# A change to a kernel

A Trainium2 kernel in raw Bass. Each change is traced through the code before it is run; then its result is given, and at the end why.

## The inputs

From the reference program:

~~~python
D_MODEL = 1024
BATCH = 1
SEQ = 1024
DEPTH = 1
MIX_WIDTH = D_MODEL
HG_HEADS = 4
HG_DK = 128
HG_DV = 128
HG_KEY_WIDTH = HG_HEADS * HG_DK
HG_VAL_WIDTH = HG_HEADS * HG_DV
HG_CHUNK = 64
ATT_HEADS = 8
ATT_KV_HEADS = 2
ATT_GROUP = ATT_HEADS // ATT_KV_HEADS
ATT_HD = 64
ATT_Q_WIDTH = ATT_HEADS * ATT_HD
ATT_KV_WIDTH = ATT_KV_HEADS * ATT_HD
WINDOW = 128
ATT_BLOCK = 128
HG_COLS = 2 * HG_KEY_WIDTH + 2 * HG_VAL_WIDTH
ATT_COLS = ATT_Q_WIDTH + 2 * ATT_KV_WIDTH
IN_COLS = HG_COLS + ATT_COLS
D_FF = 2816
CONV_W = 3
EPS = 1e-6
POOL_WINDOWS = (2, 4, 8, 16)
N_POOL_GROUPS = len(POOL_WINDOWS)
POOL_GROUP_DIM = D_MODEL // 8
POOL_W = N_POOL_GROUPS * POOL_GROUP_DIM
FOX_HEADS = 8
FOX_HEAD_DIM = 64
FOX_W = FOX_HEADS * FOX_HEAD_DIM
Q_BLOCK = 128
OFF_POOL = 0
OFF_Q = OFF_POOL + POOL_W
OFF_K = OFF_Q + FOX_W
OFF_V = OFF_K + FOX_W
OFF_F = OFF_V + FOX_W
OFF_GP = OFF_F + FOX_HEADS
OFF_GF = OFF_GP + D_MODEL
IN_W = OFF_GF + D_MODEL
N_MEM = 256
X_HEADS = 4
def setup_inputs(seed=0):
    out = dict(first_inputs(seed))
    for name, value in second_inputs(seed + 1).items():
        if name != "x":
            out[name + "_2"] = value
    return out
def setup_inputs(seed=0):
    import zlib
    import numpy as np
    out = dict(_drawn_inputs(seed))
    spreads = {}
    factors = {'b_attn': 3.208,
     'hg_norm_w': 4.715,
     'sinks': 8.0,
     'norm_ffn_w': 3.562,
     'conv_b': 4.933,
     'conv_b_2': 8.0}
    for name, (base, spread) in spreads.items():
        noise = np.random.default_rng([zlib.crc32(name.encode()), seed]).standard_normal(out[name].shape)
        drawn = base * np.exp(spread * noise) if base else spread * noise
        out[name] = __import__('jax').numpy.asarray(drawn.astype(out[name].dtype))
    for name, factor in factors.items():
        out[name] = (out[name] * factor).astype(out[name].dtype)
    return out
~~~

## The kernel

This version passes the check below. Parts that the changes do not touch are left out, as marked.

~~~python
from contextlib import ExitStack
import concourse.bass as bass
from concourse import mybir
F32 = mybir.dt.float32
F32R = mybir.dt.float32r
BF16 = mybir.dt.bfloat16
I32 = mybir.dt.int32
U8 = mybir.dt.uint8
ALU = mybir.AluOpType
ACT = mybir.ActivationFunctionType
AX = mybir.AxisListType
P = 128
T = 1024
D = 1024
KT = D // P
HALF = 512
CH = 256
DFF = 2816
FG = DFF // CH
# ... lines 20 to 23 left out
HG = 4
# ... lines 25 to 83 left out
        for slot, _ in chunks:
            used[slot] += iters
    return out
def program(nc, a, out):
# ... lines 88 to 90 left out
        slot = segments[name][1][pos][0]
# ... lines 92 to 101 left out
    with ExitStack() as ctx:
        def sb(name, shape, dt=F32):
            return ctx.enter_context(nc.sbuf_tensor(name, shape, dt))
        def sem(name):
            return ctx.enter_context(nc.semaphore(name))
# ... lines 107 to 112 left out
        XTr, XT = two_names("XT", [P, KT, T])
        UH, UHf = two_names("UH", [P, KT, T])
        UL, ULf = two_names("UL", [P, KT, T])
        raw = [sb(f"raw{s}", [P, 2048]) for s in range(2)]
        WH, WHf = two_names("WH", [P, 7680])
        WL, WLf = two_names("WL", [P, 7680])
# ... lines 119 to 122 left out
        aH, aHf = two_names("aH", [P, 2, T])
        aL, aLf = two_names("aL", [P, 2, T])
# ... lines 125 to 147 left out
        def half(h):
            return slice(h * HALF, (h + 1) * HALF)
# ... lines 150 to 190 left out
        class Stage:
# ... lines 192 to 204 left out
            def after(self, e, back=1):
# ... lines 206 to 227 left out
        class Enter(Stage):
# ... lines 229 to 261 left out
            def scalar(self, act):
                prow = PR.rearrange("p (t n) -> p t n", t=4)
                act.wait_ge(consts_ready, 1)
                for t, names in enumerate(PARAM_ROWS):
                    for name, n in names:
                        _, at, _ = PCOL[name]
                        if name == "conv_w_2a":
                            src = a["conv_w_2"].rearrange("o c (m p) -> (o c m) p", p=P)[0:88]
                        elif name == "conv_w_2b":
                            src = a["conv_w_2"].rearrange("o c (m p) -> (o c m) p", p=P)[88:132]
                        elif name == "conv_w":
                            src = a[name].rearrange("o c (m p) -> (o c m) p", p=P)
                        elif len(a[name].shape) == 1:
                            src = a[name].rearrange("(m p) -> m p", p=P)
                        else:
                            src = a[name].rearrange("o (m p) -> (o m) p", p=P)[0:n]
# ... lines 278 to 354 left out
            def vector(self, dve):
# ... lines 356 to 381 left out
                def low(h):
                    for k in range(KT):
                        dve.wait_ge(*self.hi[h](k + 1))
                        dve.scalar_tensor_tensor(out=UL[:, k, half(h)], in0=PS[:, self.bank(h, k), :], scalar=pc("norm_mix_w", k),
                                                 in1=UH[:, k, half(h)].bitcast(F32), op0=ALU.mult, op1=ALU.subtract).then_inc(self.lo[h].sem, 1)
# ... lines 387 to 414 left out
        class HalfNorm:
            def __init__(self, phases, banks, y=None, residual=None, store=False, on_tensor=(), kept=False):
# ... lines 417 to 420 left out
                n, split = len(phases), kinds[-1] in ("split", "turned")
# ... lines 422 to 532 left out
            def add(self, dve, h, k):
# ... lines 534 to 562 left out
            def high(self, act, h, ks):
                for k in ks:
                    act.wait_ge(*self.u_ready[h](self.u0 + k + 1))
                    act.activation(UH[:, k, half(h)], self.weighted_input(h, k), ACT.Copy).then_inc(self.hi[h].sem, 1)
# ... lines 567 to 570 left out
            def low_weighted(self, dve, h, ks):
                for k in ks:
                    dve.wait_ge(*self.hi[h](k + 1))
                    dve.scalar_tensor_tensor(out=UL[:, k, half(h)], in0=XT[:, k, half(h)], scalar=pc(self.phases[-1][1], k),
                                             in1=UH[:, k, half(h)].bitcast(F32), op0=ALU.mult, op1=ALU.subtract).then_inc(self.lo[h].sem, 1)
            def low(self, dve, h, k):
                dve.wait_ge(*self.hi[h](k + 1))
                dve.tensor_tensor(UL[:, k, half(h)], self.weighted_input(h, k), UH[:, k, half(h)].bitcast(F32),
                                  ALU.subtract).then_inc(self.lo[h].sem, 1)
            def split(self, dve, h, ks):
# ... lines 581 to 583 left out
                for k in ks:
                    if self.kept and k == 0:
                        dve.wait_ge(*self.stored[h](64))
                    if k >= 2:
                        dve.wait_ge(*self.lo[h](k - 1))
# ... lines 589 to 593 left out
        class Join(Stage):
# ... lines 595 to 604 left out
            def tile(self, pe, n):
# ... lines 606 to 611 left out
                if n == 0:
                    pe.wait_ge(*first.lo(1))
# ... lines 614 to 625 left out
            def scalar(self, act):
                norm = self.norm
                act.wait_ge(*self.first.wo_full(16))
                act.wait_ge(*self.first.lo(1))
                for h in range(2):
                    act.dma_start(XT[:, :, half(h)], xres.rearrange("(k p) t -> p k t", p=P)[:, :, half(h)]).then_inc(self.res[h].sem, 16)
                for n in range(2 * KT):
                    h, t = n // KT, n % KT
                    act.wait_ge(*self.free(n + 1))
                    norm.square(act, h, 0, t, XT[:, t, half(h)])
# ... lines 636 to 638 left out
                        norm.rstd(act, 0, 0)
# ... lines 640 to 646 stand in the diff
                    h, t = n // KT, n % KT
# ... lines 648 to 650 left out
                    dve.tensor_tensor(XT[:, t, half(h)], PS[:, n % 4, :], XT[:, t, half(h)], ALU.add).then_inc(self.free.sem, 1)
                    if n >= 1:
                        norm.accumulate(dve, (n - 1) // KT, 0, (n - 1) % KT)
# ... lines 654 to 664 stand in the diff
            SHARED = {"tap": "hgrn_fk", "c1": "hgrn_lnf", "c2": "hgrn_scan", "gate": "hgrn_ex", "prod": "hgrn_mr", "utap": "hgrn_dd", "u1": "hgrn_pl",
                      "u2": "hgrn_pr", "x_sum": "hgrn_e0", "x_hi": "hgrn_q0", "x_low": "hgrn_de", "snap": "hgrn_ke", "w_sum": "hgrn_tk",
                      "w_hi": "hgrn_kc", "w_low": "hgrn_kv", "a_hi": "hgrn_sq", "a_low": "hgrn_ss", "rows_hi": "hgrn_l2", "rows_ready": "hgrn_r2",
# ... lines 668 to 678 stand in the diff
                return counter(self.SHARED.get(what, "ffn_" + what), total)
            def setup(self):
                s, n = self.count, 2 * FG
                self.n = n
                self.g_full, self.u_full, self.head_half = s("g_full", 2), s("u_full", 2), s("head_half", 2)
                self.m_full, self.snap, self.comb = s("m_full", 14 * self.GROUPS), s("snap", 6 * self.GROUPS), s("comb", 6 * self.GROUPS)
# ... lines 685 to 687 left out
                self.strip_loaded = [s(f"strip_loaded{j}", 16 * self.GROUPS) for j in range(2)]
                self.w_sum, self.w_hi, self.w_low = s("w_sum", 8 * self.GROUPS), s("w_hi", 14 * self.GROUPS), s("w_low", 14 * self.GROUPS)
# ... lines 690 to 692 left out
                self.ring_loaded = [s(f"ring_loaded{j}", 16 * len(range(j, self.CHUNKS, self.RING))) for j in range(self.RING)]
# ... lines 694 to 700 stand in the diff
                self.up = [sc(0, T), sc(T, T)]
                self.g = [sc(2 * T, T), sc(3 * T, T)]
            def product(self, c, p):
                return self.m_full(self.order.index((c, p)) + 1)
# ... lines 705 to 718 stand in the diff
                n = self.at(g, f) + 1
                return self.c2(n) if which == 0 else self.u2(n) if self.second else self.prod(n)
            def pair_full(self, act, which, g, f):
                if g == 0:
# ... lines 723 to 734 stand in the diff
                at = self.BASE[c % 2] + j * 4 * P
                return t[:, at:at + 4 * P].rearrange("p (k n) -> p k n", k=4)
# ... lines 737 to 743 stand in the diff
                return self.product(c - 2, self.UNITS[j])
# ... lines 745 to 767 stand in the diff
                    return self.y_full(KT * (n // FG + 1))
# ... lines 769 to 779 left out
            def head(self, pe):
                for h in range(2):
                    for slot, full in ((0, self.g_full), (1, self.u_full)):
# ... lines 783 to 787 left out
                        for k in range(KT):
                            self.norm.beside(pe, h, slot, k)
                            if slot == 0:
                                pe.wait_ge(*self.norm.lo[h](k + 1))
                            half_tiles(pe, H, L, (0, 1), k, KT, h, (4 * slot + h, 4 * slot + 2 + h), full if h else self.head_half if slot else None)
# ... lines 793 to 804 stand in the diff
                    pe.wait_ge(*self.snapped(c, 5))
                elif p == 7:
                    pe.wait_ge(*self.snapped(c, 6))
                elif p == 4:
                    pe.wait_ge(*self.combined(c, 22))
# ... lines 810 to 814 left out
                mm.then_inc(self.m_full.sem, 1)
            def part(self, pe, n, m):
# ... lines 817 to 828 left out
            def parts(self, pe, n, ms):
# ... lines 830 to 832 left out
                for m in ms:
                    if n == 0:
                        pe.wait_ge(*self.pair_read(self.BANK[m] // 4, self.GROUPS, self.BANK[m] // 2 % 2))
# ... lines 836 to 842 left out
            def last_parts(self, pe):
# ... lines 844 to 847 left out
                for m in range(KT):
                    self.part(pe, n, m)
                    self.part(pe, n + 1, m).then_inc(self.y_full.sem, 1)
            def down_first(self, pe):
# ... lines 852 to 862 left out
                self.last_parts(pe)
                pe.wait_ge(*self.y_free(KT + 4))
            def down_second(self, pe):
                self.parts(pe, 0, range(6))
                for m in range(6):
                    self.parts(pe, 1, (m,))
                    self.then.turn(pe, m)
                for m in range(2):
# ... lines 871 to 887 left out
                    self.down_first(pe)
# ... lines 889 to 906 stand in the diff
                def gate_tap(g, f):
                    _, _, w2, b = self.taps(g, f, 0)
                    self.pair_full(act, 0, g, f)
                    if g:
                        act.wait_ge(*self.act_stored(16 * g))
                    act.activation(self.g[f], self.tokens_of(0, f), ACT.Identity, bias=b, scale=w2).then_inc(self.tap.sem, 1)
                def gate(g, f):
                    act.wait_ge(*self.c2(self.at(g, f) + 1))
                    act.activation(self.g[f], self.g[f], ACT.Gelu_apprx_tanh if self.second else ACT.Silu).then_inc(self.gate.sem, 1)
                def up_taps(g):
                    if not self.second:
                        return
                    for f in self.halves(g):
# ... lines 920 to 923 left out
                        act.activation(self.up[f], self.tokens_of(1, f), ACT.Identity, bias=b, scale=w2).then_inc(self.utap.sem, 1)
                def ring_high(n):
                    act.wait_ge(*self.loaded(n))
# ... lines 927 to 956 stand in the diff
                ring_high(1)
# ... lines 958 to 994 left out
                then.high(act, 1, range(KT))
                then.keep(act, 1)
# ... lines 997 to 1019 stand in the diff
                def combine(c, what):
                    def block(b):
                        return PS[:, 4 * (c % 2) + b, :]
# ... lines 1023 to 1038 stand in the diff
                                             op0=ALU.mult, op1=ALU.add).then_inc(s1.sem, 1)
                    dve.wait_ge(*s1(n + 1))
                    dve.scalar_tensor_tensor(out=o[:, 2:T], in0=z[:, 0:T - 2], scalar=w0, in1=o[:, 2:T],
                                             op0=ALU.mult, op1=ALU.add).then_inc(s2.sem, 1)
                def gate(g, f):
                    w0, w1, _, _ = self.taps(g, f, 0)
                    older(self.g[f], self.tokens_of(0, f), w0, w1, self.tap, self.at(g, f), self.c1, self.c2)
                def up_conv(g, f):
                    w0, w1, _, _ = self.taps(g, f, 22)
                    older(self.up[f], self.tokens_of(1, f), w0, w1, self.utap, self.at(g, f), self.u1, self.u2)
                def multiply(g, f):
                    if self.second:
                        dve.wait_ge(*self.u2(self.at(g, f) + 1))
                    else:
# ... lines 1053 to 1123 stand in the diff
                        dve.wait_ge(*self.res[h](32))
                    x = XT[:, m, half(h)]
                    dve.tensor_tensor(x, PS[:, self.BANK[m], :], x, ALU.add).then_inc(self.y_free.sem, 1)
# ... lines 1127 to 1157 left out
                dve.wait_ge(*then.lo[0](KT))
# ... lines 1159 to 1168 left out
                dve.wait_ge(*then.lo[1](KT))
                then.renew(dve, 1, range(KT), sums=False)
            def columns_of(self, i):
                g, which = i // 2 + 1, i % 2
# ... lines 1173 to 1175 left out
            def sync(self, sp):
                down = a["w_down_2" if self.second else "w_down"].rearrange("o (k p) n -> p (o k) n", p=P)
                acts = act_rows.rearrange("(k p) t -> p k t", p=P)
                def load_strip(c):
                    if c < 2:
                        sp.wait_ge(w_ready[c], bases[self.seg + "_head"][c] + 2)
                    else:
                        sp.wait_ge(*self.w_sum(4 * (c - 2) + 4))
                        sp.wait_ge(*self.w_low(7 * (c - 2) + 7))
                    sp.dma_start(raw[c % 2][:].rearrange("p (k n) -> p k n", k=KT), self.columns_of(c)).then_inc(self.strip_loaded[c % 2].sem, 16)
                def load_rows(n):
                    if n < 2:
                        c = 2 * self.GROUPS - 2 + n
                        sp.wait_ge(*self.w_sum(4 * c + 4))
                        sp.wait_ge(*self.w_low(7 * c + 7))
                    else:
                        sp.wait_ge(*self.rows_ready(n - 1))
                    k = 2 * (n % FG)
                    sp.dma_start(raw[n % 2][:].rearrange("p (k n) -> p k n", k=2), down[:, k:k + 2, :]).then_inc(self.rows_loaded[n % 2].sem, 16)
# ... lines 1195 to 1198 left out
                    sp.dma_start(acts[:, 2 * g:2 * g + 2, :], sc(2 * T, 2 * T).rearrange("p (f t) -> p f t", f=2)).then_inc(self.act_stored.sem, 16)
# ... lines 1200 to 1211 stand in the diff
                        sp.wait_ge(*self.act_stored(16 * FG))
                    k = 2 * (n % FG)
                    sp.dma_start(self.ring(ULf, aLf, n), acts[:, k:k + 2, half(n // FG)]).then_inc(self.ring_loaded[n % self.RING].sem, 16)
                def residual(b, h):
# ... lines 1216 to 1227 stand in the diff
                        load_strip(2 * g + 2)
                        store_acts(g)
                        load_strip(2 * g + 3)
                    else:
                        load_rows(0)
                        store_acts(g)
                        load_rows(1)
# ... lines 1235 to 1251 stand in the diff
                    if n + 3 < self.CHUNKS:
                        load_acts(n + 3)
                    if not self.second and 4 <= n < 8:
                        residual(n % 2, n // 2 - 2)
                sp.wait_ge(*self.rows_ready(self.CHUNKS))
            def gpsimd(self, pool):
                def units(c):
# ... lines 1259 to 1293 stand in the diff
                        if j < 4:
# ... lines 1295 to 1307 left out
        class First(Stage):
# ... lines 1309 to 1549 left out
            def scalar(self, act):
# ... lines 1551 to 1614 left out
                def load_rows(dst, src, h, loaded, what):
                    load(dst, src[h * P:(h + 1) * P, :], loaded, what + str(h))
# ... lines 1617 to 1721 left out
                last = HG - 1
# ... lines 1723 to 1742 left out
                def high(u):
                    g, b = u // 8, u % 8
                    act.wait_ge(*self.wo_full(u + 1))
                    act.activation(UH[:, 4 + 2 * g:6 + 2 * g, b * P:(b + 1) * P], PS[:, 6 + u % 2, 0:CH].rearrange("p (t n) -> p t n", t=2),
                                   ACT.Copy).then_inc(self.wo_hi.sem, 1)
# ... lines 1748 to 1769 left out
            def vector(self, dve):
# ... lines 1771 to 1774 left out
                def halves(t, m):
                    v = t.rearrange("p (n h m) -> p n h m", h=2, m=m)
                    return v[:, :, 0, :], v[:, :, 1, :]
# ... lines 1778 to 1907 left out
                def low(u):
                    g, b = u // 8, u % 8
                    dve.wait_ge(*self.wo_hi(u + 1))
                    t = UL[:, 4 + 2 * g:6 + 2 * g, b * P:(b + 1) * P]
                    dve.tensor_tensor(t, PS[:, 6 + u % 2, 0:CH].rearrange("p (t n) -> p t n", t=2),
                                      UH[:, 4 + 2 * g:6 + 2 * g, b * P:(b + 1) * P].bitcast(F32), ALU.subtract).then_inc(self.wo_lo.sem, 1)
# ... lines 1914 to 1932 left out
        class Second(Stage):
# ... lines 1934 to 2136 left out
            def scalar(self, act):
# ... lines 2138 to 2184 left out
                def gate(q):
# ... lines 2186 to 2254 left out
            def high(self, act, gs):
                for g in gs:
                    act.activation(UH[:, g, :], XTf[:, g * T:(g + 1) * T], ACT.Copy).then_inc(self.hi.sem, 1)
# ... lines 2258 to 2337 left out
        class Branches(Stage):
# ... lines 2339 to 2384 left out
            def scalar(self, act):
# ... lines 2386 to 2390 left out
                def high(k):
                    if k % 2 == 0:
                        act.wait_ge(*second.turned_loaded[1 + k // 2](16))
                    act.activation(UH[:, 4 + k, :], (aHf, aLf)[k // 2][:, k % 2, :], ACT.Copy).then_inc(second.hi.sem, 1)
# ... lines 2395 to 2406 left out
            def vector(self, dve):
                second = self.second
                def low(k):
                    dve.wait_ge(*second.hi(4 + k + 1))
                    dve.tensor_tensor(UL[:, 4 + k, :], (aHf, aLf)[k // 2][:, k % 2, :], UH[:, 4 + k, :].bitcast(F32), ALU.subtract).then_inc(second.lo.sem, 1)
# ... lines 2412 to 2427 left out
        class Chain(Stage):
            UNITS = 16
# ... lines 2430 to 2456 left out
            def residual(k, h):
                t = (aHf, aLf)[k // 4][:].rearrange("p a (b n) -> p (a b) n", b=2)
                return t[:, k % 4, :]
            @staticmethod
            def product(k, h):
                return (UHf, ULf)[k // 4][:, 4 + k % 4, half(1)] if h else Chain.residual(k, 0)
# ... lines 2463 to 2468 left out
            def mix_tiles(self, pe):
                norm = self.mixed
                def part(n, ks):
# ... lines 2472 to 2613 left out
            def scalar(self, act):
# ... lines 2615 to 2655 left out
                def high(g):
                    act.wait_ge(*self.o_full(g + 1))
                    act.activation(UH[:, g % 4, half(g // 4)], PS[:, 7, :], ACT.Copy).then_inc(self.o_hi.sem, 1)
# ... lines 2659 to 2700 left out
                joined.high(act, 0, (6,))
                joined.logarithm(act, 1, 0)
                joined.high(act, 0, (7,))
                joined.root(act, 1, 0)
                for j in range(4):
# ... lines 2706 to 2712 stand in the diff
                    dve.tensor_tensor(UL[:, k, half(h)], XT[:, k, half(h)], UH[:, k, half(h)].bitcast(F32), ALU.subtract)\
                       .then_inc(self.m_lo[h].sem, 1)
            def vector(self, dve):
# ... lines 2716 to 2753 left out
                def low(g):
                    dve.wait_ge(*self.o_hi(g + 1))
                    dve.tensor_tensor(UL[:, g % 4, half(g // 4)], PS[:, 7, :], UH[:, g % 4, half(g // 4)].bitcast(F32),
                                      ALU.subtract).then_inc(self.o_lo.sem, 1)
# ... lines 2758 to 2815 left out
                for t, ks in ((4, (0, 1)), (5, (2,)), (6, (3,)), (7, (4,))):
                    joined.split(dve, 0, ks)
# ... lines 2818 to 2824 stand in the diff
                c = counter
# ... lines 2826 to 2833 left out
            def residual(self, b, i):
                return (UHf, ULf)[b // 4][:, 2 * (b % 4) + i, half(0)]
# ... lines 2836 to 2845 left out
            def turned_act_half(self, act, i):
                act.wait_ge(*self.full(i + 1))
                act.activation(self.residual(self.BLOCKS[i], 0), PS[:, 4, :], ACT.Copy).then_inc(self.turned_act.sem, 1)
            def turned_dve_half(self, dve, i):
                dve.wait_ge(*self.full(i + 1))
                dve.tensor_copy(self.residual(self.BLOCKS[i], 1), PS[:, 5, :]).then_inc(self.turned_dve.sem, 1)
# ... lines 2852 to 2866 left out
            def weighted(self, dve, m):
# ... lines 2868 to 2870 left out
                dve.tensor_tensor(XT[:, m // 2, half(m % 2)], PS[:, self.ffn.BANK[m % KT], :], self.w[:, half(m % 2)], ALU.mult).then_inc(self.ffn.y_free.sem, 1)
# ... lines 2872 to 2882 left out
            def store(self, sp):
                for b in range(NBLK):
                    for i, at in enumerate((half(0), half(1)) if b == 7 else (slice(0, T),)):
                        sp.wait_ge(*self.done(b + i + 1))
                        sp.dma_start(out[b * P:(b + 1) * P, at], XT[:, b, at]).then_inc(self.st[(b + i) % 4].sem, 16)
# ... lines 2888 to 2896 left out
        second = Second("second", final)
        second.then = branches = Branches("branches", second)
        mixed = HalfNorm([("post", "mix_post_g_2"), ("turned", "xa_pre_g_2")], ((4, 5), (6, 6)), y=lambda k, h: XT[:, k, half(h)], residual=Chain.residual)
        joined = HalfNorm([("post", "xa_post_g_2"), ("split", "ffn_pre_g_2")], ((6, 4), (5, 7)), y=Chain.product, residual=lambda k, h: XT[:, k, half(h)],
                          kept=True, on_tensor=((0, 1), (1, 1)))
# ... lines 2902 to 2906 left out
        block = ctx.enter_context(nc.Block())
# ... lines 2908 to 2937 left out
        def _(pool):
# ... lines 2939 to 2964 left out
            for seg, (iters, chunks) in segments.items():
                def body(i, first=False):
                    for pos, (slot, src) in enumerate(chunks):
# ... lines 2968 to 2978 left out
                        for j in range(5):
# ... lines 2980 to 2982 left out
                            if j:
                                cols = slice((j - 1) * n, j * n)
                                pool.wait_ge(hi_done[slot], u * 4 + j)
                                low = pool.tensor_tensor(wl[slot][:, cols], raw[slot % 2][:, cols], wh[slot][:, cols].bitcast(F32), ALU.subtract)
# ... lines 2987 to 2997 left out
        def run(e, method, own):
            for stage in stages:
                stage.after(e)
                part = {"tensor": stage.tensor, "scalar": stage.scalar, "vector": stage.vector}[method]
# ... lines 3002 to 3026 left out
~~~

## The check

Each version is built for the chip and then run in the instruction-level simulator with its race detector on. The run must end, and the outputs must be finite and agree with the reference within bounds. A version can fail by a data race, a semaphore race, a deadlock, NaN or inf, wrong values, a read of memory that it has not written, or a refusal by the build. The simulator fills memory that was never written with NaN and refuses most reads of bytes that still belong to an earlier tile. The race detector takes semaphore waits and drains, with what follows from them, as order. Queue order serves between TensorE's matmuls and transposes, except in the row-tile case below; on another engine it does not order a compute instruction's write after an earlier compute instruction's read, whatever the distance. It also counts as data races, when nothing orders them, two engines on one PSUM bank and 32-partition quadrant, reads included; two matmuls from different row tiles of one tiling mode into one bank and quadrant; and two Pool instructions in which different Q7 cores both read or both write the same 16 partitions, the cores being counted from each operand's start partition. A wait on an engine's compute instruction covers its earlier compute instructions. Most reads of SBUF or PSUM bytes last written under another tensor's name are refused, padding included.

## Change 1, to the kernel above

~~~diff
--- before.py
+++ after.py
@@ -640,7 +640,6 @@
                     if n >= KT + 2 and t < 6:
                         norm.high(act, 0, (2 * t - 4, 2 * t - 3))
                 norm.rstd(act, 1, 0)
-                norm.high(act, 1, range(KT))
             def vector(self, dve):
                 norm = self.norm
                 for n in range(2 * KT):
@@ -654,11 +653,9 @@
                     if n >= KT + 2 and t < 6:
                         norm.split(dve, 0, (2 * t - 4, 2 * t - 3))
                 norm.accumulate(dve, 1, 0, KT - 1)
-                norm.split(dve, 1, range(KT))
         class FFN(Stage):
             GROUPS = FG - 1
             CHUNKS = 2 * FG
-            SLOTS = (2, 0, 1)
             RING = 6
             BANK = (2, 3, 0, 1, 6, 7, 4, 5)
             BASE = (4096, 0)
@@ -668,11 +665,14 @@
                       "d_full": "hgrn_n1", "y_full": "hgrn_n2", "y_free": "hgrn_oo", "ring_loaded0": "hgrn_f_loaded",
                       "ring_loaded1": "hgrn_q_loaded", "ring_loaded2": "hgrn_v_loaded", "ring_loaded3": "hgrn_g_loaded"}
             UNITS = (1, 5, 6, 3, 7, 2, 4)
-            SUMS = (5, 6, 3, 7)
-            BLOCK = {1: 2, 6: 2, 7: 2, 4: 2, 5: 1, 3: 1, 2: 0}
+            SUMS = {1: 1, 2: 2, 4: 3, 6: 4}
+            FIRST_TWO = ((0, 1), (0, 5), (0, 2), (1, 1), (1, 5), (1, 2), (0, 6), (1, 6), (0, 7), (1, 7), (0, 4), (0, 3), (1, 4), (1, 3))
+            FIRST_UNITS = (0, 1, 5, 2, 4, 6, 3)
+            BLOCK = {1: 0, 6: 0, 7: 0, 4: 0, 5: 3, 3: 3, 2: 1}
             def __init__(self, name, seg, second, norm, before, then_norm):
                 self.seg, self.second = seg, second
                 self.norm, self.before, self.then = norm, before, then_norm
+                self.SLOTS = (2, 0, 1) if second else (2, 1, 0)
                 self.follows = True
                 super().__init__(name)
             def count(self, what, total):
@@ -694,7 +694,7 @@
                 self.a_hi, self.a_low = s("a_hi", self.CHUNKS), s("a_low", self.CHUNKS)
                 self.d_full, self.y_full, self.y_free = s("d_full", self.CHUNKS - 3), s("y_full", 2 * KT), s("y_free", 2 * KT)
                 self.res = [s(f"res{h}", 32) for h in range(2)]
-                self.order = tuple((c, p) for c in range(2 * self.GROUPS) for p in self.UNITS)
+                self.order = self.FIRST_TWO + tuple((c, p) for c in range(2, 2 * self.GROUPS) for p in self.UNITS)
                 self.snaps = [(c, p) for c, p in self.order if p in (1, 5, 6)]
                 release(self.seg + "_head", 0, self.g_full, 2, 0)
                 release(self.seg + "_head", 1, self.u_full, 2, 0)
@@ -705,14 +705,14 @@
             def snapped(self, c, p):
                 return self.snap(self.snaps.index((c, p)) + 1)
             def snapshot(self, c, p):
-                slot = {1: 0, 5: 1, 6: 2}[p]
+                slot = {1: (0, 2, 0), 5: (1, 3, 1), 6: (0, 2, 2)}[p][min(c, 2)]
                 return sc(4 * T + slot * HALF, HALF)
             def combined(self, c, what):
-                return self.comb(3 * c + (12, 22, 11).index(what) + 1)
+                return self.comb(3 * c + ((11, 22, 21) if c < 2 else (21, 22, 11)).index(what) + 1)
             def tokens_of(self, c, f):
                 return pair(2 * (c % 2) + f)
             def halves(self, g):
-                return (1, 0) if g == 0 else (0, 1)
+                return (0, 1) if g < 2 else (1, 0)
             def at(self, g, f):
                 return 2 * g + self.halves(g).index(f)
             def pair_read(self, which, g, f):
@@ -723,12 +723,12 @@
                     act.wait_ge(*(self.u_full if which else self.g_full)(f + 1))
                 elif f == 0:
                     act.wait_ge(*self.combined(2 * g - 2 + which, 11))
-                    act.wait_ge(*self.combined(2 * g - 2 + which, 12))
+                    act.wait_ge(*self.product(2 * g - 2 + which, 4))
                 else:
-                    act.wait_ge(*self.product(2 * g - 2 + which, 4))
+                    act.wait_ge(*self.combined(2 * g - 2 + which, 21))
                     act.wait_ge(*self.combined(2 * g - 2 + which, 22))
             def unit_order(self, c):
-                return (0, 5, 6, 1, 2, 3, 4) if c == 0 else tuple(range(7))
+                return self.FIRST_UNITS if c < 2 else tuple(range(7))
             def unit(self, c, j):
                 return 7 * c + self.unit_order(c).index(j) + 1
             def operand(self, t, c, j):
@@ -737,7 +737,7 @@
             def operand_raw(self, c, j):
                 src = raw[c % 2][:].rearrange("p (k n) -> p k n", k=KT)
                 p = self.UNITS[j]
-                return src[:, 0:4, 0:P] if p == 1 else src[:, 4:8, 0:P] if p == 2 else src[:, 4:8, P:CH] if p == 4 else self.operand(WLf, c, j)
+                return src[:, 0:4, 0:P] if p == 1 else src[:, 4:8, 0:P] if p == 2 else src[:, 4:8, P:CH] if p == 3 else self.operand(WLf, c, j)
             def operand_free(self, c, j):
                 if c == 1:
                     return self.g_full(2) if j < 4 else self.u_full(2)
@@ -745,23 +745,23 @@
             def product_input(self, p, k):
                 h0, h1 = half(0), half(1)
                 if p == 1:
-                    return UH[:, k, h0], UL[:, k, h0]
+                    return UH[:, k, h1], UL[:, k, h1]
                 if p == 2:
+                    return UH[:, 4 + k, h1], UL[:, 4 + k, h1]
+                if p == 4:
                     return UH[:, 4 + k, h0], UL[:, 4 + k, h0]
-                if p == 3:
-                    return UH[:, 4 + k, h1], UL[:, 4 + k, h1]
                 if p == 5:
                     return aH[:, k // 2, half(k % 2)], aL[:, k // 2, half(k % 2)]
                 if p == 6:
-                    return XTr[:, 4 + k, h1], XTr[:, k, h0]
+                    return UL[:, k, h0], XTr[:, k, h1]
                 if p == 7:
-                    return UH[:, k, h1], XTr[:, k, h1]
-                return UL[:, k, h1], XTr[:, 4 + k, h0]
+                    return UH[:, k, h0], XTr[:, k, h0]
+                return XTr[:, 4 + k, h0], XTr[:, 4 + k, h1]
             def ring(self, t, ta, n):
                 r = n % self.RING
-                if r in (0, 1):
-                    return ta[:, r, :].rearrange("p (k n) -> p k n", k=2)
-                at = {2: 4, 3: 6, 4: 0, 5: 2}[r]
+                if r in (2, 3):
+                    return ta[:, r - 2, :].rearrange("p (k n) -> p k n", k=2)
+                at = {0: 0, 1: 2, 4: 4, 5: 6}[r]
                 return t[:, at:at + 2, half(1)]
             def chunk_done(self, n):
                 if n % FG == FG - 1 or n == self.CHUNKS - 2:
@@ -793,12 +793,12 @@
             def product_of(self, pe, c, p):
                 which, j = c % 2, self.UNITS.index(p)
                 pe.wait_ge(*self.w_low(self.unit(c, j)))
-                if p == 1:
+                if p in (1, 2):
+                    pe.wait_ge(*self.pair_read(which, c // 2, 0))
+                elif p == 5:
                     pe.wait_ge(*self.pair_read(which, c // 2, 1))
-                elif p in (2, 5):
-                    pe.wait_ge(*self.pair_read(which, c // 2, 0))
-                if c == 0 and p in (5, 6, 7, 4):
-                    pe.wait_ge(*self.x_low((5, 6, 7, 4).index(p) + 1))
+                if c == 0 and p in (5, 6, 7, 3):
+                    pe.wait_ge(*self.x_low((5, 6, 7, 3).index(p) + 1))
                 if p == 6:
                     pe.wait_ge(*self.snapped(c, 1))
                 elif p == 3:
@@ -889,18 +889,20 @@
             def scalar(self, act):
                 then, norm = self.then, self.norm
                 def input_high(j, out, src):
-                    act.wait_ge(*self.x_sum((1, 3, 3, 4)[j]))
-                    if j == 2:
-                        act.wait_ge(*self.u_full(2))
+                    act.wait_ge(*self.x_sum((1, 3, 2, 4)[j]))
+                    if j == 3:
+                        act.wait_ge(*self.x_low(1))
                     act.activation(out, src, ACT.Copy).then_inc(self.x_hi.sem, 1)
                 def weight_high(j):
-                    if j in (1, 2, 3, 4):
-                        act.wait_ge(*self.w_sum(j))
-                    elif j == 0:
+                    if j in self.SUMS:
+                        act.wait_ge(*self.w_sum(self.SUMS[j]))
+                    else:
                         act.wait_ge(*self.strip_loaded[0](16))
                     act.activation(self.operand(WH, 0, j), self.operand_raw(0, j), ACT.Copy).then_inc(self.w_hi.sem, 1)
                 def snap(c, p):
-                    if c >= 1 and p == 1:
+                    if (c, p) in ((0, 6), (1, 6)):
+                        act.wait_ge(*self.combined(c, 11))
+                    elif c >= 2 and p == 1:
                         act.wait_ge(*self.comb(3 * c))
                     act.wait_ge(*self.product(c, p))
                     act.activation(self.snapshot(c, p), PS[:, 4 * (c % 2) + self.BLOCK[p], :], ACT.Copy).then_inc(self.snap.sem, 1)
@@ -927,30 +929,39 @@
                     act.activation(self.ring(UH, aH, n), self.ring(ULf, aLf, n), ACT.Copy).then_inc(self.a_hi.sem, 1)
                 def joined(t):
                     return t[:].rearrange("p a (b n) -> p (a b) n", b=2)
-                for j in (0, 5, 6):
+                norm.high(act, 1, range(KT))
+                for j in self.FIRST_UNITS[:2]:
                     weight_high(j)
-                input_high(0, joined(aH), joined(aLf))
-                for j in (1, 2, 3, 4):
+                input_high(0, joined(aH), XT[:, 4:8, half(0)])
+                for j in self.FIRST_UNITS[2:4]:
                     weight_high(j)
-                input_high(1, XTr[:, 4:8, half(1)], XT[:, 0:4, half(0)])
                 for f in self.halves(0):
                     gate_tap(0, f)
+                for j in self.FIRST_UNITS[4:]:
+                    weight_high(j)
                 for f in self.halves(0):
                     gate(0, f)
                 up_taps(0)
-                input_high(2, UH[:, 0:4, half(1)], XT[:, 0:4, half(1)])
-                input_high(3, UL[:, 0:4, half(1)], XT[:, 4:8, half(0)])
+                input_high(1, UL[:, 0:4, half(0)], XT[:, 0:4, half(1)])
+                input_high(2, UH[:, 0:4, half(0)], XT[:, 0:4, half(0)])
+                for c, p in self.snaps[:4]:
+                    snap(c, p)
+                input_high(3, XTr[:, 4:8, half(0)], XT[:, 4:8, half(1)])
+                for c, p in self.snaps[4:6]:
+                    snap(c, p)
+                for f in self.halves(1):
+                    gate_tap(1, f)
                 for g in range(1, FG):
                     c = 2 * g - 2
-                    for p in (1, 5, 6):
-                        snap(c, p)
-                    gate_tap(g, 0)
-                    gate_tap(g, 1)
-                    snap(c + 1, 1)
-                    gate(g, 0)
-                    snap(c + 1, 5)
-                    snap(c + 1, 6)
-                    gate(g, 1)
+                    if g > 1:
+                        for p in (1, 5, 6):
+                            snap(c, p)
+                        for f in self.halves(g):
+                            gate_tap(g, f)
+                        for p in (1, 5, 6):
+                            snap(c + 1, p)
+                    for f in self.halves(g):
+                        gate(g, f)
                     if g < FG - 1:
                         up_taps(g)
                 ring_high(0)
@@ -997,23 +1008,20 @@
             def vector(self, dve):
                 then = self.then
                 lo4, hi4, h0, h1 = slice(0, 4), slice(4, 8), half(0), half(1)
-                def weight_sums(c):
+                def weight_sums(c, which=(5, 6, 7, 4)):
                     src = raw[c % 2][:].rearrange("p (k n) -> p k n", k=KT)
                     a11, a12, a21, a22 = (src[:, 4 * b:4 * b + 4, f * P:(f + 1) * P] for f in range(2) for b in range(2))
-                    s1, s2, s4, s3 = (self.operand(WLf, c, j) for j in (1, 2, 3, 4))
+                    t1, t2, t3, t4 = (self.operand(WLf, c, self.UNITS.index(p)) for p in (5, 6, 7, 4))
                     dve.wait_ge(*self.strip_loaded[c % 2](16 * (c // 2) + 16))
-                    if c == 1:
-                        dve.wait_ge(*self.u_full(2))
-                    elif c:
-                        dve.wait_ge(self.m_full.sem, max(self.product(c - 2, p)[1] for p in self.SUMS))
-                    dve.tensor_tensor(s1, a21, a22, ALU.add).then_inc(self.w_sum.sem, 1)
-                    dve.wait_ge(*self.w_sum(4 * c + 1))
-                    dve.tensor_tensor(s2, s1, a11, ALU.subtract).then_inc(self.w_sum.sem, 1)
-                    dve.wait_ge(*self.w_sum(4 * c + 2))
-                    dve.tensor_tensor(s4, a12, s2, ALU.subtract).then_inc(self.w_sum.sem, 1)
-                    dve.tensor_tensor(s3, a11, a21, ALU.subtract).then_inc(self.w_sum.sem, 1)
-                def input_sum(out, x, y):
-                    dve.tensor_tensor(out, x, y, ALU.subtract).then_inc(self.x_sum.sem, 1)
+                    for p in which:
+                        out, x, y, after = {5: (t1, a21, a11, 0), 6: (t2, a22, t1, 1), 7: (t3, a22, a21, 0), 4: (t4, a12, t2, 2)}[p]
+                        if c:
+                            dve.wait_ge(*self.operand_free(c, self.UNITS.index(p)))
+                        if after:
+                            dve.wait_ge(*self.w_sum(4 * c + after))
+                        dve.tensor_tensor(out, x, y, ALU.subtract).then_inc(self.w_sum.sem, 1)
+                def input_sum(out, x, y, op=ALU.subtract):
+                    dve.tensor_tensor(out, x, y, op).then_inc(self.x_sum.sem, 1)
                 def input_low(j, out, src, hi):
                     dve.wait_ge(*self.x_hi(j + 1))
                     dve.tensor_tensor(out, src, hi.bitcast(F32), ALU.subtract).then_inc(self.x_low.sem, 1)
@@ -1023,16 +1031,16 @@
                     if what == 11:
                         dve.wait_ge(*self.snapped(c, 1))
                         dve.wait_ge(*self.product(c, 2))
-                        dve.tensor_tensor(block(0), block(0), self.snapshot(c, 1), ALU.add).then_inc(self.comb.sem, 1)
-                    elif what == 12:
+                        dve.tensor_tensor(block(1), block(1), self.snapshot(c, 1), ALU.add).then_inc(self.comb.sem, 1)
+                    elif what == 21:
                         dve.wait_ge(*self.snapped(c, 6))
                         dve.wait_ge(*self.product(c, 3))
-                        dve.tensor_tensor(block(1), block(1), self.snapshot(c, 6), ALU.add).then_inc(self.comb.sem, 1)
+                        dve.tensor_tensor(block(3), block(3), self.snapshot(c, 6), ALU.add).then_inc(self.comb.sem, 1)
                     else:
                         dve.wait_ge(*self.pair_read(c % 2, c // 2, 1))
                         dve.wait_ge(*self.snapped(c, 5))
                         dve.wait_ge(*self.product(c, 7))
-                        dve.tensor_tensor(block(3), block(2), self.snapshot(c, 5), ALU.add).then_inc(self.comb.sem, 1)
+                        dve.tensor_tensor(block(2), block(0), self.snapshot(c, 5), ALU.add).then_inc(self.comb.sem, 1)
                 def older(o, z, w0, w1, ready, n, s1, s2):
                     dve.wait_ge(*ready(n + 1))
                     dve.scalar_tensor_tensor(out=o[:, 1:T], in0=z[:, 0:T - 1], scalar=w1, in1=o[:, 1:T],
@@ -1053,71 +1061,74 @@
                         self.pair_full(dve, 1, g, f)
                     dve.wait_ge(*self.gate(self.at(g, f) + 1))
                     dve.tensor_tensor(self.g[f], self.up[f] if self.second else self.tokens_of(1, f), self.g[f], ALU.mult).then_inc(self.prod.sem, 1)
-                def ups(g, c=None):
+                def up(g, f):
                     if self.second:
-                        for f in self.halves(g):
-                            up_conv(g, f)
-                            if c is not None and f == 0:
-                                weight_sums(c)
-                    for f in self.halves(g):
-                        multiply(g, f)
-                    if c is not None and not self.second:
-                        weight_sums(c)
+                        up_conv(g, f)
+                    multiply(g, f)
                 def ring_low(n):
                     dve.wait_ge(*self.a_hi(n + 1))
                     dve.tensor_tensor(self.ring(UL, aL, n), self.ring(ULf, aLf, n), self.ring(UH, aH, n).bitcast(F32), ALU.subtract).then_inc(self.a_low.sem, 1)
                 def joined(t):
                     return t[:].rearrange("p a (b n) -> p (a b) n", b=2)
-                dve.wait_ge(*self.norm.u_ready[1](self.norm.u0 + KT))
-                input_sum(joined(aLf), XT[:, lo4, h1], XT[:, lo4, h0])
+                norm = self.norm
+                dve.wait_ge(*norm.hi[0](KT))
+                dve.wait_ge(*norm.lo[0](KT))
+                input_sum(XT[:, hi4, h0], XT[:, lo4, h0], XT[:, hi4, h0], ALU.add)
                 weight_sums(0)
-                dve.wait_ge(*self.x_sum(1))
-                dve.wait_ge(*self.norm.hi[1](KT))
-                input_sum(XT[:, lo4, h1], XT[:, hi4, h1], XT[:, lo4, h1])
-                input_sum(XT[:, lo4, h0], XT[:, hi4, h1], joined(aLf))
-                dve.wait_ge(*self.x_sum(3))
-                input_sum(XT[:, hi4, h0], XT[:, hi4, h0], XT[:, lo4, h0])
-                input_low(0, joined(aL), joined(aLf), joined(aH))
+                norm.split(dve, 1, range(KT))
+                weight_sums(1, (5, 6))
+                dve.wait_ge(*self.head_half(2))
+                input_sum(XT[:, lo4, h0], XT[:, lo4, h1], XT[:, lo4, h0])
+                input_low(0, joined(aL), XT[:, hi4, h0], joined(aH))
                 for f in self.halves(0):
                     gate(0, f)
+                dve.wait_ge(*norm.hi[1](KT))
+                dve.wait_ge(*norm.lo[1](KT))
+                dve.wait_ge(*self.x_sum(2))
+                input_sum(XT[:, lo4, h1], XT[:, hi4, h0], XT[:, lo4, h1])
+                for f in self.halves(0):
+                    if self.second:
+                        up_conv(0, f)
+                    else:
+                        multiply(0, f)
+                dve.wait_ge(*self.x_sum(3))
+                input_sum(XT[:, hi4, h1], XT[:, hi4, h1], XT[:, lo4, h1])
                 dve.wait_ge(*self.x_sum(4))
-                input_low(1, XTr[:, lo4, h0], XT[:, lo4, h0], XTr[:, hi4, h1])
+                input_low(1, XTr[:, lo4, h1], XT[:, lo4, h1], UL[:, lo4, h0])
+                combine(0, 11)
+                input_low(2, XTr[:, lo4, h0], XT[:, lo4, h0], UH[:, lo4, h0])
+                weight_sums(1, (7, 4))
+                combine(1, 11)
+                input_low(3, XTr[:, hi4, h1], XT[:, hi4, h1], XTr[:, hi4, h0])
                 if self.second:
-                    for f in self.halves(0):
-                        up_conv(0, f)
-                    weight_sums(1)
-                    for f in self.halves(0):
-                        multiply(0, f)
-                else:
-                    for f in self.halves(0):
-                        multiply(0, f)
-                    weight_sums(1)
-                input_low(2, XTr[:, lo4, h1], XT[:, lo4, h1], UH[:, lo4, h1])
-                input_low(3, XTr[:, hi4, h0], XT[:, hi4, h0], UL[:, lo4, h1])
-                for what in (12, 22, 11):
-                    combine(0, what)
+                    multiply(0, 0)
+                combine(0, 22)
+                if self.second:
+                    multiply(0, 1)
+                combine(0, 21)
                 gate(1, 0)
+                combine(1, 22)
                 gate(1, 1)
-                combine(1, 12)
-                combine(1, 22)
+                combine(1, 21)
                 weight_sums(2)
-                combine(1, 11)
+                up(1, 0)
+                weight_sums(3)
+                up(1, 1)
                 for g in range(2, FG):
                     c, more = 2 * g - 2, g + 1 < FG
-                    ups(g - 1, c + 1)
-                    for what in (12, 22, 11):
-                        combine(c, what)
-                    gate(g, 0)
-                    if more:
-                        weight_sums(c + 2)
-                    gate(g, 1)
-                    combine(c + 1, 12)
-                    combine(c + 1, 22)
-                    if not more:
-                        ring_low(0)
-                    combine(c + 1, 11)
-                ring_low(1)
-                ups(FG - 1)
+                    for part in range(2):
+                        d = c + part
+                        combine(d, 21)
+                        combine(d, 22)
+                        (up if part else gate)(g, 1)
+                        if part and not more:
+                            ring_low(0)
+                        combine(d, 11)
+                        if more:
+                            weight_sums(d + 2)
+                        elif part:
+                            ring_low(1)
+                        (up if part else gate)(g, 0)
                 def add_half(m, h):
                     dve.wait_ge(*self.y_full(KT * h + m + 1))
                     if m == 0:
@@ -1200,12 +1211,12 @@
                 def load_acts(n):
                     last = 2 * self.GROUPS - 1
                     if n == 0:
-                        sp.wait_ge(*self.product(last, 5))
+                        sp.wait_ge(*self.product(last, 1))
                         sp.wait_ge(*self.act_stored(16 * (FG - 1)))
                     elif n == 2:
-                        sp.wait_ge(*self.product(last, 3))
+                        sp.wait_ge(*self.product(last, 5))
                     elif n == 4:
-                        sp.wait_ge(*self.product(last, 4))
+                        sp.wait_ge(*self.product(last, 2))
                     elif n >= 6:
                         sp.wait_ge(*self.chunk_done(n - 6))
                     if n == FG - 1:
@@ -1216,12 +1227,12 @@
                     xs = xres.rearrange("(k p) t -> p k t", p=P)
                     if b == 0:
                         sp.wait_ge(*self.norm.stored[h](64))
-                    sp.wait_ge(*self.product(2 * self.GROUPS - 1, (6, 7, 4, 6)[2 * b + h]))
+                    sp.wait_ge(*self.product(2 * self.GROUPS - 1, (7, 6, 3, 3)[2 * b + h]))
                     sp.dma_start(XT[:, 4 * b:4 * b + 4, half(h)], xs[:, 4 * b:4 * b + 4, half(h)]).then_inc(self.res[h].sem, 16)
                 load_strip(0)
                 load_strip(1)
+                load_strip(2)
                 store_acts(0)
-                load_strip(2)
                 load_strip(3)
                 for g in range(1, FG - 1):
                     if g + 1 < FG - 1:
@@ -1235,17 +1246,15 @@
                 load_acts(0)
                 load_acts(1)
                 load_acts(2)
+                load_acts(3)
                 if self.second:
                     residual(0, 1)
                     residual(1, 1)
-                load_acts(3)
-                load_rows(2)
-                if self.second:
+                    residual(1, 0)
                     residual(0, 0)
                 load_acts(4)
-                if self.second:
-                    residual(1, 0)
                 load_acts(5)
+                load_rows(2)
                 store_acts(FG - 1)
                 for n in range(3, self.CHUNKS):
                     load_rows(n)
@@ -1259,35 +1268,33 @@
                     order = self.unit_order(c)
                     def high(j):
                         pool.wait_ge(*self.operand_free(c, j))
-                        if j in (1, 2, 3, 4):
-                            pool.wait_ge(*self.w_sum(4 * c + j))
-                        elif j == 0:
+                        if j in self.SUMS:
+                            pool.wait_ge(*self.w_sum(4 * c + self.SUMS[j]))
+                        else:
                             pool.wait_ge(*self.strip_loaded[c % 2](16 * (c // 2) + 16))
                         pool.tensor_copy(self.operand(WH, c, j), self.operand_raw(c, j)).then_inc(self.w_hi.sem, 1)
                     def low(j):
                         pool.wait_ge(*self.w_hi(self.unit(c, j)))
                         if j in (1, 2):
-                            pool.wait_ge(*self.w_sum(4 * c + j + 1))
+                            pool.wait_ge(*self.w_sum(4 * c + (2 if j == 1 else 4)))
                         pool.tensor_tensor(self.operand(WL, c, j), self.operand_raw(c, j), self.operand(WH, c, j).bitcast(F32), ALU.subtract)\
                             .then_inc(self.w_low.sem, 1)
                     if c == 0:
                         for j in order:
                             low(j)
                         return
-                    high(0)
-                    for j in range(1, 7):
-                        high(j)
-                        low(j - 1)
-                    low(6)
+                    high(order[0])
+                    for i in range(1, 7):
+                        high(order[i])
+                        low(order[i - 1])
+                    low(order[6])
                 def rows(n):
                     slot = self.SLOTS[n % 3]
                     pool.wait_ge(*self.rows_loaded[n % 2](16 * (n // 2) + 16))
                     if n == 0:
                         pool.wait_ge(*self.product(2 * self.GROUPS - 2, 4))
-                    elif n == 1:
-                        pool.wait_ge(*self.product(2 * self.GROUPS - 1, 3))
-                    elif n == 2:
-                        pool.wait_ge(*self.product(2 * self.GROUPS - 1, 4))
+                    elif n < 3:
+                        pool.wait_ge(*self.product(2 * self.GROUPS - 1, 4 if slot else 3))
                     else:
                         pool.wait_ge(*self.chunk_done(n - 3))
                     for j in range(5):
@@ -2706,7 +2713,6 @@
                     joined.squares(act, 1, 1, (2 * j, 2 * j + 1))
                     joined.keep_pair(act, 1, j)
                 joined.rstd(act, 1, 1)
-                joined.high(act, 1, range(KT))
             def low_input(self, dve, h, ks):
                 for k in ks:
                     dve.wait_ge(*self.m_hi[h](k + 1))
@@ -2818,7 +2824,6 @@
                     joined.accumulate(dve, 1, 0, t)
                 joined.split(dve, 0, (5, 6, 7))
                 joined.renew(dve, 1, range(KT), sums=False)
-                joined.split(dve, 1, range(KT))
         class Closing:
             BLOCKS = (4, 5, 6, 7, 0, 1, 2, 3)
             def __init__(self):
~~~

### Trace

1. The hunks in order.
   - Join.scalar and Join.vector lose `norm.high(act, 1, ...)` and `norm.split(dve, 1, ...)`. The last two hunks remove the same calls on `joined` in Chain.
   - FFN constants: `SUMS` becomes a dict, `FIRST_TWO`, `FIRST_UNITS` and a new `BLOCK` appear, and `SLOTS` depends on the segment.
   - `order` starts with `FIRST_TWO`, so `product` and `snaps` counts change for strips 0 and 1.
   - `snapshot`, `combined`, `halves`, `pair_full`, `unit_order`, `operand_raw`, `product_input` and `ring` are remapped.
   - `product_of` has new `pair_read` and `x_low` waits.
   - FFN.scalar has a new order of highs, taps and snaps.
   - FFN.vector has new weight sums, input sums, combines and loop.
   - FFN.sync and FFN.gpsimd have new load and unit order, and new `product` waits.

2. Is the algebra still right? The raw blocks are a11, a12 (feature half 0, k low/high) and a21, a22. The sums are t1 = a21−a11, t2 = a22−t1, t3 = a22−a21 and t4 = a12−t2. With b11, b12, b21, b22 for k low/high × token half, the inputs are S = b11+b21 (p5), b12−b11 (p7), S−b12 (p6) and b22−S+b12 (p3).
   - Block 0 collects p1, p6, p7, p4 and ends at a11·b11 + a12·b21.
   - Block 1 is p2 + snapshot p1 = a12·b22 + a11·b12.
   - Block 2 is (p1+p6+p7) + snapshot p5 = a21·b11 + a22·b21.
   - Block 3 is p5+p3 + snapshot(p1+p6) = a21·b12 + a22·b22.
   All four are right.

3. Do weight sums and units match? `weight_sums(0)` increments `w_sum` for p5, p6, p7, p4, that is units 1, 2, 4, 6, and `SUMS = {1: 1, 2: 2, 4: 3, 6: 4}` agrees. t1 is an input of t2, and pool's in-place low of unit 1 waits for sum 2. Unit 2's low waits for sum 4, after t4 has read t2. For strip 1 the same counts are 5 to 8. This closes.

4. Is the moved split safe for the input sums? Sum 1 writes `XT[:, hi4, h0]` after `norm.hi[0](KT)` and `norm.lo[0](KT)`. Sum 2 overwrites `XT[:, lo4, h0]`, which sum 1 read on the same engine. A DVE wait on `w_sum(1)` in `weight_sums(0)` lies between them, and that increment comes after sum 1, so the write is ordered. Sum 2 reads half 1 after `low` has waited for `hi[1]`. Sum 3 waits for `x_sum(2)`, sum 4 for `x_sum(3)`. The UH/UL low-k half-0 tiles are overwritten after `head_half(2)`, through `x_sum(2)` or `x_sum(3)`. `input_high(3)` overwrites `XT[4:8, h0]` after `x_low(1)` and `x_sum(4)`. No fault shows here. The bodies of `split` and `after` are partly left out and nothing rests on them.

5. Does DVE's early `weight_sums(1, (5, 6))` block the head? It waits for `g_full(2)`, which needs `lo[1](8)`. `split` on DVE comes before it, and `norm.high(act, 1, ...)` opens the scalar part. The head can finish.

6. Counts of the interleaved products. `m_full` values are: (0,1)=1, (0,5)=2, (0,2)=3, (1,1)=4, (1,5)=5, (1,2)=6, (0,6)=7, (1,6)=8, (0,7)=9, (1,7)=10, (0,4)=11, (0,3)=12, (1,4)=13, (1,3)=14. `snaps` filters that list: (0,1)=1, (0,5)=2, (1,1)=3, (1,5)=4, (0,6)=5, (1,6)=6. ScalarE issues `self.snaps[:4]` and then `[4:6]`, so the snap counts match issue order.

7. Do the `comb` counts match issue order too? The target is `3 * c + ((11, 22, 21) if c < 2 else (21, 22, 11)).index(what) + 1`:
   - strip 0: 11→1, 22→2, 21→3;
   - strip 1: 11→4, 22→5, 21→6.
   The DVE code issues `combine(0, 11)`, `combine(1, 11)`, `combine(0, 22)`, `combine(0, 21)`, `combine(1, 22)`, `combine(1, 21)`, each adding 1. The semaphore therefore reaches 2 at (1,11), 3 at (0,22) and 4 only at (0,21). Products and snaps are numbered by `index` in an interleaved list; the combines are still numbered strip by strip. Three targets are off: (1,11) waits for 4 although it is the second, (0,22) waits for 2 although it is the third, and (0,21) waits for 3 although it is the fourth.

8. Who waits on these? ScalarE in `snap`: `if (c, p) in ((0, 6), (1, 6)): act.wait_ge(*self.combined(c, 11))`. For (0,6) this is `comb` ≥ 1, which is met. For (1,6) it is `comb` ≥ 4.
   - `comb` = 4 needs `combine(0, 21)`, which first does `dve.wait_ge(*self.product(0, 3))`, `m_full` ≥ 12.
   - TensorE must issue (1,7), number 10, before (0,4) and (0,3). For p == 7 it does `pe.wait_ge(*self.snapped(c, 6))`, here `snap` ≥ 6.
   - `snap` = 6 is the increment of `snap(1, 6)`, which sits behind the ScalarE wait for `comb` ≥ 4.
   The cycle is ScalarE snap(1,6) → DVE combine(0,21) → TensorE (0,3) → queue behind (1,7) → ScalarE snap(1,6).

9. Can anything else raise `comb`? Only `combine` increments it. The DVE queue reaches 3: `combine(0, 22)` needs product(0,7) = 9, which TensorE gives after snap 5. It then waits at `combine(0, 21)`. `combine(1, 22)` and `combine(1, 21)` lie behind it, and the first needs product(1,7) in any case. MATMULs start and complete in program order by the Trainium skill's page "TensorE: Matmul & The Clock Gate", so (0,3) cannot pass (1,7). `m_full` stays at 9 within this stage. The base offset of `counter` shifts targets and values alike, so it does not help.

10. Does the too-low target of (0,22) race first? TensorE (0,4) would wait for `comb` ≥ 2 and could write bank 0 while DVE reads it in `combine(0, 22)`. But (0,4) is number 11, behind the blocked (1,7), so it is never issued. Likewise `gate_tap(1, f)` on ScalarE is behind `snap(1, 6)`. These mismatches stay hidden.

11. Remaining places. Snapshots: for c = 0, p1 and p6 share slot 0 and p5 has slot 1; for c = 1 they are 2, 2 and 3. The (0,6) overwrite of slot 0 is held by `combined(0, 11)` = 1, which is right. Pool's strip-1 units wait for `operand_free` and `w_sum` 5 to 8, given by DVE before the blocked combines, so nothing there stops earlier. The `ring` remap, rows and residual loads come after the last strip and are never reached.

12. Weighing. The cycle in step 8 uses printed waits only, does not depend on timing, and occurs in the first FFN segment. The possible bank-0 race of step 10 lies behind it. The remaining uncertainty is a race in the moved normalisation, whose body is partly left out. The forecast is that the kernel stops making progress at `snap(1, 6)`.

Verdict before the run: it deadlocks (chance of passing: 3 in 100).

### Result

The version deadlocked.

~~~text
DeadlockException: Deadlock detected!
simulate(): machine quiescent with 34 timeline(s) still parked — deadlock:
  core 0 I-1232: parked on SemWait { wait: SyncWait { sync_type: semaphore, id: 164, ant_name: Some("hgrn_tk"), wait_mode: sem_ge_imm, wait_value: Some(13), wait_reg: None }, receive_overhead_ns: 35 }
  core 0 I-18761: parked on SemWait { wait: SyncWait { sync_type: semaphore, id: 208, ant_name: Some("ffn_comb"), wait_mode: sem_ge_imm, wait_value: Some(4), wait_reg: None }, receive_overhead_ns: 4 }
  core 0 I-194: parked on SemWait { wait: SyncWait { sync_type: semaphore, id: 164, ant_name: Some("hgrn_tk"), wait_mode: sem_ge_imm, wait_value: Some(16), wait_reg: None }, receive_overhead_ns: 0 }
  core 0 I-22095: parked on SemWait { wait: SyncWait { sync_type: semaphore, id: 207, ant_name: Some("ffn_m_full"), wait_mode: sem_ge_imm, wait_value: Some(12), wait_reg: None }, receive_overhead_ns: 7 }
  core 0 I-7207: parked on SemWait { wait: SyncWait { sync_type: semaphore, id: 162, ant_name: Some("hgrn_ke"), wait_mode: sem_ge_imm, wait_value: Some(10), wait_reg: None }, receive_overhead_ns: 29 }
[cut]
~~~

## Trying a fix

Steps 7 to 9 found it. `ffn_comb` 4 is ScalarE before `snap(1, 6)`. `ffn_m_full` 12 is DVE in `combine(0, 21)`. `hgrn_ke` 10 is `snap` 6 plus a base, likely 4, on TensorE. `hgrn_tk` 13 and 16 are likely strip 2's sums, downstream. The message is cut.

~~~diff
--- before.py
+++ after.py
@@ -669,4 +669,5 @@
             FIRST_TWO = ((0, 1), (0, 5), (0, 2), (1, 1), (1, 5), (1, 2), (0, 6), (1, 6), (0, 7), (1, 7), (0, 4), (0, 3), (1, 4), (1, 3))
             FIRST_UNITS = (0, 1, 5, 2, 4, 6, 3)
+            FIRST_COMBINED = ((0, 11), (1, 11), (0, 22), (0, 21), (1, 22), (1, 21))
             BLOCK = {1: 0, 6: 0, 7: 0, 4: 0, 5: 3, 3: 3, 2: 1}
             def __init__(self, name, seg, second, norm, before, then_norm):
@@ -709,5 +710,7 @@
                 return sc(4 * T + slot * HALF, HALF)
             def combined(self, c, what):
-                return self.comb(3 * c + ((11, 22, 21) if c < 2 else (21, 22, 11)).index(what) + 1)
+                if c < 2:
+                    return self.comb(self.FIRST_COMBINED.index((c, what)) + 1)
+                return self.comb(3 * c + (21, 22, 11).index(what) + 1)
             def tokens_of(self, c, f):
                 return pair(2 * (c % 2) + f)
~~~

The six targets now follow DVE's issue order. `snap(1, 6)` waits for 2, so TensorE reaches (0,3), and (0,4) waits for 3, closing the hidden bank-0 race. Later strips keep their numbers, and `comb(3 * c)` still covers all earlier combines. The total stays `6 * GROUPS`. Later waits traced in printed code close. The risk is a second fault, in the moved normalisation, the fourth snapshot slot or the ring reuse, where left-out lines matter. Chance of passing: 77 in 100.

The patched version failed with a data race.

~~~text
PsumBankConflict: PSUM bank conflict (core 0): PE WRITE(PS) and the earlier Activation READ(PS) both use PSUM bank 4, partitions 0-31, and nothing orders them: the earlier instruction is Activation instruction #1295 and engine PE is only synchronized with Activation instructions through #1294. Two engines may not access one 2048-byte PSUM bank within the same 32-partition quadrant at the same time, reads included and whether or not their bytes overlap (here partitions 0-127 on Activation and 0-127 on PE): the bank is one single-ported RAM per partition and the hardware does not arbitrate. On trn2 the NEFF runs to completion and NRT reports TRAINIUM_NC_ERROR_TYPE_PSUM_COLLISION (NRT_EXEC_COMPLETED_WITH_ERR, code 1004), a colliding read can return corrupted data and a colliding Activation or DVE write is mostly dropped; measured for every pairing of a PE write, an Activation read or write and a DVE read or write in one block, clean across quadrants and across banks. Order the two with a semaphore wait, or put them on different banks. (neuron-cc's scheduler fences such pairs, in a pass 
~~~

### A second try, on top of the first

The first fault is gone; another that it hid shows. TensorE writes bank 4 while ScalarE's read #1295 is unordered, sync reaching #1294; the message ends cut. Bank 4 is block 0 of the odd strips, pair (1, 0). In `down_second`, `parts(pe, 0, range(6))` covers banks 2, 3, 0, 1, 6 and 7, so its last up wait is `pair_read(1, GROUPS, 1)`; then `then.turn(pe, m)` likely writes banks 4 and 5, which `turned_act_half` and `turned_dve_half` read. Formerly `halves(g)` was (0, 1), and the wait for f = 1 covered f = 0. The change makes it (1, 0), leaving the `up_taps` read for f = 0, the very next one, uncovered. Before the first turn, TensorE must wait for `pair_read(1, GROUPS, 0)`; this keeps the new half order. `parts` waits per bank elsewhere.

~~~diff
--- before.py
+++ after.py
@@ -868,4 +868,5 @@
             def down_second(self, pe):
                 self.parts(pe, 0, range(6))
+                pe.wait_ge(*self.pair_read(1, self.GROUPS, 0))
                 for m in range(6):
                     self.parts(pe, 1, (m,))
~~~

The wait is `u2` of the last group's second half, 22 of 22. It follows the ScalarE tap and both DVE reads of banks 4 and 5, so the first turn is ordered behind all of them. DVE reaches it after `combine(d, 11)` and `ring_low(1)`, which need only products already issued and ring loads, so no cycle appears. The identification of the turn rests on a left-out body, and a later clash in the closing part remains possible. Chance of passing: 80 in 100.

The patched version passed the check.

The run confirms both repairs together; the second hunk was never run without the first, and the patched version was not run on a chip. Both cure their faults, and the new half order stays. The second wait also holds `self.parts(pe, 1, (0,))`, on bank 2, which does not need it. "which need only products already issued and ring loads" is false: `ring_low(1)` also waits for ScalarE's `a_hi`, and `combine(d, 11)` for a snapshot. The second cause is inferred: the body of `turn` and some lines of `up_taps` are left out, though the added wait did end the reported conflict.

## Why change 1 failed

Two rules from the code decide the case.

The first: where the compute instructions of one queue raise a semaphore, a wait's target stands for a position in that queue's issue order. A target below the position of the needed increment leaves the work unordered unless another wait or an explicit drain orders it; a target above it also waits for later work, and deadlocks if that work depends on the waiter. Before the change `order` ran strip by strip, and so did the combines, so numbering them by `3 * c` was right. `FIRST_TWO` interleaves strips 0 and 1, and the combines follow it. A chip would hang too: the Trainium skill's page "Debugging Trainium Hangs" names unsatisfiable semaphore waits as a cause.

The second: a wait for a count raised by a compute instruction covers the compute that its queue issued earlier, never what it does later. With `halves` at (0, 1) the wait for half 1 also covered half 0, and with (1, 0) in the last group it does not. By the Trainium skill's page "PSUM — Partial Sum Buffer", two engines in one bank and quadrant at once raise an error on the chip.

The trace in hindsight. The forecast was right. Step 7 decided it by setting the `combined` targets beside the issue order, and step 8 closed the cycle. Step 4 says that nothing rests on the left-out bodies, but the input-sum and head checks in steps 4 and 5 lean on the body of `split`. Step 9's claim about what raises `comb` rests on printed lines alone.

The deadlock came before any race in the moved normalisation, the doubt of step 12, and the pass of the patched version shows none there. The too-low target of (0,22), 2 instead of 3, which step 10 found hidden behind (1,7), would open a race only once the target of (1,11) alone were put right (not run). In change 1 itself (0,4) comes after (1,7), which waits for `snap(1, 6)`, and that one waits for `comb` 4. The target of (0,21), 3 instead of 4, is too low as well, and for `gate_tap(1, 1)` it is covered by the same ScalarE wait for 4. The patched version gives both the right value.

The trace did not examine `down_second`, where the new `halves` order left a read of bank 4 uncovered. The deadlock hid that fault, and the first try's run showed it.

To carry over. When a change interleaves work that shares a counting semaphore, list the increments in the order in which the queue issues them and compare each wait's target with that list. Check every index formula separately, because here the products and snaps were renumbered and the combines wrongly. When a change reverses an order, look also for later code that relied on one wait to cover both parts.
